# A change to a kernel

A Trainium2 kernel in raw Bass. Each change is traced through the code before it is run; then its result is given, and at the end why.

## The inputs

From the reference program:

~~~python
D_MODEL = 2048
BATCH = 1
SEQ = 256
DEPTH = 1
CHUNK = 64
MIX_WIDTH = D_MODEL
GLA_HEADS = 4
GLA_DV = MIX_WIDTH // 2 // GLA_HEADS
GLA_DK = GLA_DV // 2
GLA_GATE_RANK = 16
GLA_TAU = 16.0
RET_HEADS = 4
RET_DV = MIX_WIDTH // 2 // RET_HEADS
RET_DK = RET_DV
ROPE_BASE = 10000.0
PEER_HEADS = 8
PEER_NKEYS = 128
PEER_N = PEER_NKEYS * PEER_NKEYS
PEER_QDIM = 256
PEER_TOPK = 16
PEER_TOKEN_BLOCK = 128
LN_EPS = 1e-5
DEEPNORM_ALPHA = (2 * DEPTH) ** 0.25
DEEPNORM_BETA = (8 * DEPTH) ** -0.25
PROJ_SIZES = (GLA_HEADS * GLA_DK, GLA_HEADS * GLA_DK, GLA_HEADS * GLA_DV, GLA_HEADS * GLA_DV, GLA_GATE_RANK,
              RET_HEADS * RET_DK, RET_HEADS * RET_DK, RET_HEADS * RET_DV, RET_HEADS * RET_DV)
PROJ_COLS = sum(PROJ_SIZES)
VALUE_SLOTS = (2, 7)
kernel_name = "hybrid_gla_retention_peer_block"
_drawn_inputs = setup_inputs
def setup_inputs(seed: int = 0) -> dict:
    key = jax.random.key(seed)
    ks = jax.random.split(key, 16)
    f32 = jnp.float32
    def nrm(k, shape, scale):
        return jax.random.normal(k, shape, f32) * scale
    col_scale = jnp.concatenate([jnp.full((n,), DEEPNORM_BETA if i in VALUE_SLOTS else 1.0, f32)
                                 for i, n in enumerate(PROJ_SIZES)])
    return {
        "x": nrm(ks[0], (BATCH, SEQ, D_MODEL), 1.0),
        "w_in": nrm(ks[1], (DEPTH, D_MODEL, PROJ_COLS), D_MODEL ** -0.5) * col_scale,
        "w_gla_gate_up": nrm(ks[2], (DEPTH, GLA_GATE_RANK, GLA_HEADS * GLA_DK), GLA_GATE_RANK ** -0.5),
        "b_gla_gate": nrm(ks[3], (DEPTH, GLA_HEADS * GLA_DK), 0.1),
        "gla_norm_g": 1.0 + nrm(ks[4], (DEPTH, GLA_HEADS * GLA_DV), 0.02),
        "ret_norm_g": 1.0 + nrm(ks[5], (DEPTH, RET_HEADS * RET_DV), 0.02),
        "w_out": nrm(ks[6], (DEPTH, MIX_WIDTH, D_MODEL), MIX_WIDTH ** -0.5 * DEEPNORM_BETA),
        "ln1_g": 1.0 + nrm(ks[7], (DEPTH, D_MODEL), 0.02),
        "ln1_b": nrm(ks[8], (DEPTH, D_MODEL), 0.02),
        "w_peer_q": nrm(ks[9], (DEPTH, D_MODEL, PEER_HEADS * PEER_QDIM), D_MODEL ** -0.5),
        "peer_subkeys": nrm(ks[10], (DEPTH, PEER_HEADS, 2, PEER_NKEYS, PEER_QDIM // 2), (PEER_QDIM // 2) ** -0.5),
        "peer_u": nrm(ks[11], (DEPTH, PEER_N, D_MODEL), D_MODEL ** -0.5),
        "peer_v": nrm(ks[12], (DEPTH, PEER_N, D_MODEL), DEEPNORM_BETA),
        "ln2_g": 1.0 + nrm(ks[13], (DEPTH, D_MODEL), 0.02),
        "ln2_b": nrm(ks[14], (DEPTH, D_MODEL), 0.02),
    }
def setup_inputs(seed=0):
    import zlib
    import numpy as np
    out = dict(_drawn_inputs(seed))
    spreads = {}
    factors = {'gla_norm_g': 3.24, 'ret_norm_g': 3.302, 'ln2_g': 2.781, 'ln2_b': 2.788}
    for name, (base, spread) in spreads.items():
        noise = np.random.default_rng([zlib.crc32(name.encode()), seed]).standard_normal(out[name].shape)
        drawn = base * np.exp(spread * noise) if base else spread * noise
        out[name] = jnp.asarray(drawn.astype(out[name].dtype))
    for name, factor in factors.items():
        out[name] = (out[name] * factor).astype(out[name].dtype)
    return out
~~~

## The kernel

This version passes the check below. Parts that the changes do not touch are left out, as marked.

~~~python
import numpy as np
from contextlib import ExitStack
import concourse.bass as bass
from concourse import mybir
F32 = mybir.dt.float32
F32R = mybir.dt.float32r
U32 = mybir.dt.uint32
ALU = mybir.AluOpType
ACT = mybir.ActivationFunctionType
AX = mybir.AxisListType
P = 128
T, D = 256, 2048
TT, KT = T // P, D // P
CH = 64
NCH = T // CH
GH, GDK, GDV = 4, 128, 256
RH, RDK, RDV = 4, 256, 256
RANK = 16
PH, NK, TOPK = 8, 128, 16
COL = 512
EPS = 1e-5
ALPHA = 2 ** 0.25
LOW = -3.0e38
GQ, GV, GLR = 0, 1024, 3072
RQ, RV = GLR + RANK, GLR + RANK + 2048
U_PICK, U_TURN, U_SPREAD = 25, 51, 64
UR = 6
U_UNROLL = 72
A_END, V_END, B_END, O_END, Q_END = 6, 10, 14, 18, 22
STEPS = 8
VRING = 8
LEAD = 3
RING, HI_RING = 8, 4
LEVELS = 6
LOG_GAMMA = np.log(1.0 - 2.0 ** (-5.0 - np.arange(RH, dtype=np.float32))).astype(np.float32)
KEEP = {"ident": P, "iota": P}
MIX = {"cos": T, "sin": T, "scan": T, "masks": (LEVELS + 1) * P, "decay": 3 * RH * P}
def constants():
# ... lines 39 to 56 left out
def build(nc, x, w_in, w_up, b_gate, gla_g, ret_g, w_out, ln1_g, ln1_b, w_q, subkeys, peer_u, peer_v,
          ln2_g, ln2_b, keep_c, mix_c, out):
    ctx = ExitStack()
    with ctx:
        sem = lambda name: ctx.enter_context(nc.semaphore(name))
        base = -(-nc.sbuf_base // 64) * 64
        K = 1024
        def at(name, off, shape, dt=F32):
            return nc.alloc_sbuf_tensor_at(name, shape, dt, offset=base + off)
        BIG, HT, WRK, CST = 0, 128 * K, 160 * K, 200 * K
# ... lines 67 to 101 left out
        cand = at("cand", BIG + 96 * K, [P, TT * PH, TOPK * TOPK])
        vals = at("vals", BIG + 112 * K, [P, TT, 2 * PH, TOPK])
        idx_u = at("idx_u", BIG + 114 * K, [P, TT, 2 * PH, TOPK], U32)
        idx_f = at("idx_f", BIG + 116 * K, [P, TT, PH, 2, TOPK])
        tops = at("tops", BIG + 118 * K, [P, TT * PH, TOPK])
        sel_u = at("sel_u", BIG + 119 * K, [P, TT * PH, TOPK], U32)
        sel_ab = at("sel_ab", BIG + 120 * K, [P, 2, TT * PH, TOPK], U32)
        sel_f = at("sel_f", BIG + 122 * K, [P, 2, TT * PH, TOPK])
        ijg = at("ijg", BIG + 124 * K, [P, 3, TT, P])
        u_raw = at("u_raw", WRK, [P, 2, 4 * COL])
        u_t = at("u_t", WRK + 16 * K, [P, UR, 4 * P])
        u_lo = at("u_lo", WRK + 16 * K, [P, UR, 4 * P], F32R)
        u_hi = at("u_hi", WRK + 28 * K, [P, UR, 4 * P], F32R)
        hot_j = at("hot_j", CST, [P, 4, P])
        hot_i = at("hot_i", CST + 2560, [P, 4, P])
        pick_ig = at("pick_ig", CST + 4608, [P, 2, T])
        cross_sb = [at("cross_early", CST + 2560, [P, T]), at("cross_late", CST + 6656, [P, T])]
        HALF = D // 2
        v_raw = at("v_raw", WRK, [P, VRING, HALF])
# ... lines 121 to 129 left out
        h1_dram = nc.dram_tensor("h1_dram", [T, D], F32, kind="Internal").ap()
        def cols(tensor, table, name):
            off = 0
            for k, n in table.items():
                if k == name:
                    return tensor[:, off:off + n]
                off += n
# ... lines 137 to 149 left out
        ps = ctx.enter_context(nc.psum_tensor("ps", [P, 8, 512], F32))
        def bank(i, n=1):
            return ps[:, i:i + n, :].rearrange("p a b -> p (a b)")
# ... lines 153 to 155 left out
        def tile_w(half, il):
            return act_w[:, half, :, bass.ds(il, 1), :].rearrange("p q o t -> p q (o t)")
        def by_four(row):
            return row.rearrange("p (q t) -> p q t", t=4)
        def u_bank(i):
            return bank((0, 1, 7)[i % 3])
        def slot(j, f):
            return (4 * j + f) % UR
        keep_in, mix_in, glrw_in, wup_in = sem("keep_in"), sem("mix_in"), sem("glrw_in"), sem("wup_in")
# ... lines 165 to 170 left out
        logsig_act, b_done, decay_act, decay_d, decay_done = (sem(n) for n in ("logsig_act", "b_done", "decay_act", "decay_d", "decay_done"))
        lvl_diff, lvl_exp, lvl_ready, lvl_mm, lvl_acc = (sem(n) for n in ("lvl_diff", "lvl_exp", "lvl_ready", "lvl_mm", "lvl_acc"))
        far_sb, lvl_free, o_mm, o_norm = sem("far_sb"), sem("lvl_free"), sem("o_mm"), sem("o_norm")
        rot_done, rs_mm, ra_done, ro_mm, ro_norm = (sem(n) for n in ("rot_done", "rs_mm", "ra_done", "ro_mm", "ro_norm"))
        sig_done, stat_done, rstd_done, gains_in = (sem(n) for n in ("sig_done", "stat_done", "rstd_done", "gains_in"))
        x2_in, ln1_in, h1_done, h1_out = sem("x2_in"), sem("ln1_in"), sem("h1_done"), sem("h1_out")
        h1p_done = sem("h1p_done")
        sk_in, sk_mm, sk_sb, score_mm, score_sb = (sem(n) for n in ("sk_in", "sk_mm", "sk_sb", "score_mm", "score_sb"))
        soft_d, soft_e, ijg_done, ijg_mm, ijg_sb = (sem(n) for n in ("soft_d", "soft_e", "ijg_done", "ijg_mm", "ijg_sb"))
        u_in = [sem("u_in0"), sem("u_in1")]
        ut_done, uhi_done, ulo_done, ulo_late, uparts_free, gelu_done, gelu_free = (
            sem(n) for n in ("ut_done", "uhi_done", "ulo_done", "ulo_late", "uparts_free", "gelu_done", "gelu_free"))
        cross_done, u_sum = sem("cross_done"), sem("u_sum")
        iota_done, ones_done, hot_done, spread_mm, spread_free = sem("iota_done"), sem("ones_done"), sem("hot_done"), sem("spread_mm"), sem("spread_free")
        v_in = [sem(f"v_in{i}") for i in range(4)]
        v_hi_done, m_hi_done, v_lo_done, v_free, sum_done = sem("v_hi_done"), sem("m_hi_done"), sem("v_lo_done"), sem("v_free"), sem("sum_done")
        last_in, y_done, out_done = sem("last_in"), sem("y_done"), sem("out_done")
        ln_stat, ln_rstd = sem("ln_stat"), sem("ln_rstd")
        win = w_in[0]
        w_rows = lambda w, k: w[2 * k * P:2 * (k + 1) * P, :].rearrange("(k p) n -> p k n", p=P)
        wq_rows = w_q[0].rearrange("(q f l) n -> q l f n", q=4, f=KT)
        u_rows = peer_u[0].rearrange("(i b l) (q d) -> i q l b d", b=4, l=32, q=4)
        v_rows = peer_v[0].rearrange("(i j) d -> i j d", j=P)
        def raw_count(g):
            return 16 * (g + 1) if not isinstance(g, int) or g < O_END else 16 * O_END + 64 * (g + 1 - O_END)
        def used(g, k=STEPS - 1):
            return RING + STEPS * g + k + 1
        def freed(g):
            return g + 1 if g < A_END - 2 else g + 1 - (A_END - 2)
        block = ctx.enter_context(nc.Block())
        @block.sync
        def _(sp):
            def load_step(g, k, w, col):
                sp.wait_ge(step_free, STEPS * g + k + 1)
                sp.dma_start(raw[:, k, :].rearrange("p (k n) -> p k n", k=2), w_rows(w, k)[:, :, bass.ds(col, COL)]).then_inc(raw_in[k], 16)
            def load(g, w, col):
                for k in range(STEPS):
                    load_step(g, k, w, col)
# ... lines 209 to 246 left out
                    sp.wait_ge(step_free, STEPS * g + k + 1)
                    for q in range(4):
                        sp.dma_start(raw[32 * q:32 * q + 32, k, :].rearrange("p (k n) -> p k n", k=2),
                                     wq_rows[q][:, 2 * k:2 * k + 2, col:col + COL]).then_inc(raw_in[k], 16)
                if g == O_END:
                    sp.wait_ge(h1_done, 8)
                    sp.dma_start(h1_dram.rearrange("(a p) d -> p a d", p=P), y_sb[:]).then_inc(h1_out, 16)
            sp.wait_ge(h1_out, 16)
            sp.wait_ge(tr_lo, 24)
            def load_u(ii, s):
                for q in range(4):
                    sp.dma_start(u_raw[32 * q:32 * q + 32, s, :].rearrange("p (b d) -> p b d", b=4),
                                 u_rows[bass.ds(ii * 2 + s, 1), q].rearrange("i l b d -> l (i b) d")).then_inc(u_in[s], 16)
            load_u(0, 0)
            load_u(0, 1)
            with sp.Fori(1, P // 2) as ii:
                for s in range(2):
                    sp.wait_ge(ut_done, ii * 8 + 4 * s - 4)
                    load_u(ii, s)
            sp.sem_inc(v_free, VRING)
            def load_v(i, s):
                sp.dma_start(v_raw[:, 2 * s:2 * s + 2, :].rearrange("p a b -> p (a b)"), v_rows[bass.ds(i, 1)].rearrange("i j d -> j (i d)")).then_inc(v_in[s], 16)
            for s in range(2):
                sp.wait_ge(ut_done, 4 * (P - 1) + 4 * s)
                load_v(s, s)
            sp.wait_ge(uparts_free, UR + 4 * P)
            for s in range(2, 4):
                load_v(s, s)
            sp.dma_start(h1_again[:], h1_dram.rearrange("(a p) d -> p a d", p=P)).then_inc(last_in, 16)
            sp.wait_ge(spread_mm, P - U_SPREAD)
            sp.dma_start(ln2g_sb[:], ln2_g[0:1, :].to_broadcast([P, D])).then_inc(last_in, 16)
            with sp.Fori(1, P // 4) as ii:
# ... lines 279 to 288 left out
        def act_turn(act, use, c):
            act.wait_ge(tr_done, use * 8 + c + 1)
            act.activation(xT_hi[:, 2 * c:2 * c + 2, :].rearrange("p a b -> p (a b)"), bank(4 + c % 4), ACT.Copy).then_inc(tr_hi, 1)
        @block.scalar
        def _(act):
            def hi_steps(g, ks):
                for k in ks:
                    act.wait_ge(raw_in[k], raw_count(g))
                    act.wait_ge(step_free, used(g, k - HI_RING))
                    act.activation(w_hi[:, k % HI_RING, :], raw[:, k, :], ACT.Copy).then_inc(hi_done, 1)
            def evac_n(g, dst, tile):
                act.wait_ge(step_free, used(g))
                act.activation(dst[:, tile:tile + 4, :], bank(2 * (g % 2), 2).rearrange("p (a b) -> p a b", a=4), ACT.Copy).then_inc(acc_free, 1)
            def evac_t(g):
                act.wait_ge(step_free, used(g))
                act.activation(proj_v[:, :, (g - A_END) * COL:(g - A_END + 1) * COL], ps[:, 2 * (g % 2):2 * (g % 2) + 2, :], ACT.Copy).then_inc(acc_free, 1)
            def gate(g):
                act.wait_ge(step_free, used(g))
                if g > V_END:
                    act.wait_ge(acc_free, freed(g + 1))
                act.activation(sig[:], ps[:, 2 * (g % 2):2 * (g % 2) + 2, :], ACT.Sigmoid).then_inc(sig_done, 1)
            def level_exp(l):
                act.wait_ge(lvl_diff, l + 1)
                act.activation(lvl_e[:], lvl_e[:], ACT.Abs)
                act.drain()
                if l == 0:
                    act.wait_ge(lvl_free, 1)
                act.activation(lvl_x, lvl_e[:].rearrange("p h t -> p (h t)"), ACT.Exp, scale=-1.0).then_inc(lvl_exp, 1)
            def later_turns(g, use, lead=LEAD):
                for k in range(4, STEPS):
                    hi_steps(g, (k,))
                    act_turn(act, use, k - 4 + lead)
                for c in range(4 + lead, 8):
                    act_turn(act, use, c)
# ... lines 323 to 391 left out
            def evac_scores(n):
                act.wait_ge(score_mm, n + 1)
                act.activation(scores[:, :, 4 * n:4 * n + 4, :].rearrange("p a r k -> p a (r k)"), ps[:, 4 + 2 * (n % 2):6 + 2 * (n % 2), :], ACT.Copy).then_inc(score_sb, 1)
            for g in range(O_END + 1, Q_END):
# ... lines 396 to 402 left out
            def u_high(ii, j, fs):
                for f in fs:
                    act.wait_ge(ut_done, ii * 24 + 4 * j + f + 1)
                    act.activation(u_hi[:, slot(j, f), :], u_t[:, slot(j, f), :], ACT.Copy).then_inc(uhi_done, 1)
            def cross(ii, j, late):
                act.wait_ge(uparts_free, ii * 24 + 4 * j + UR + 4)
                act.activation(cross_sb[late][:], u_bank(j)[:, T:2 * T], ACT.Copy).then_inc(cross_done, 1)
            def gelu(ii, j, far):
                act.wait_ge(u_sum, ii * 6 + j + 1)
                z = u_bank(j)[:, 0:T]
                act.activation(z if far else tile_w(0, ii * 6 + j), z if far else by_four(z), ACT.Gelu).then_inc(gelu_done, 1)
            def u_tile(ii, j, late=0, far=False):
                u_high(ii, j, (0, 1))
                cross(ii, j - 2, late)
                u_high(ii, j, (2, 3))
                gelu(ii, j - 2, far)
            def ones(n):
                act.activation(act_w[:, 1, 4 * n:4 * n + 4].rearrange("p q (a i) t -> p (q a) (i t)", i=P // 4), iota.unsqueeze(1).to_broadcast([P, 8, P]),
                               ACT.Copy, bias=1.0, scale=0.0).then_inc(ones_done, 1)
# ... lines 422 to 453 left out
            def v_first(s):
                act.wait_ge(v_in[s], 16)
                act.wait_ge(uparts_free, UR + 4 * (P - 1) + 2 * s + 1)
                act.activation(v_hi[:, 2 * s, :], v_raw[:, 2 * s, :], ACT.Copy).then_inc(v_hi_done, 1)
                act.wait_ge(spread_free, P - U_SPREAD)
                act.activation(by_four(m_hi[:, s, :]), tile_w(0, s), ACT.Copy).then_inc(m_hi_done, 1)
                if s:
                    cross(P // 6, 1, 1)
                    gelu(P // 6, 1, True)
                act.wait_ge(uparts_free, UR + 4 * (P - 1) + 2 * s + 2)
                act.activation(v_hi[:, 2 * s + 1, :], v_raw[:, 2 * s + 1, :], ACT.Copy).then_inc(v_hi_done, 1)
            def v_high(ii, s, half, last=False):
                vh = [v_hi4[:, 2 * s + h, :] if last else v_hi[:, 2 * (s % 2) + h, :] for h in range(2)]
                act.wait_ge(v_in[s], ii * 16 + 16)
                if not last:
                    act.wait_ge(v_free, ii * 8 + 2 * s + 5)
                act.activation(vh[0], v_raw[:, 2 * s, :], ACT.Copy).then_inc(v_hi_done, 1)
                if not last:
                    act.wait_ge(v_free, ii * 8 + 2 * s + 6)
                act.activation(by_four(m_hi4[:, s, :] if last else m_hi[:, s % 2, :]),
                               tile_w(half, ii * 4 + s - P // 2 * half), ACT.Copy).then_inc(m_hi_done, 1)
                act.activation(vh[1], v_raw[:, 2 * s + 1, :], ACT.Copy).then_inc(v_hi_done, 1)
# ... lines 476 to 479 left out
            with act.Fori(1, P // 8) as ii:
                for s in range(4):
                    v_high(ii, s, 0)
            act.wait_ge(gelu_free, P - U_SPREAD)
            with act.Fori(P // 8, P // 4 - 1) as ii:
                for s in range(4):
# ... lines 486 to 488 left out
        def cols_of(y, b):
            return y.rearrange("p (q b m) -> p q b m", q=4, b=4)[:, :, b, :]
        def stat_block(dve, y, c):
            for a in range(TT):
                dve.bn_stats(stat6[:, 4 * a + c, :], y[:, a, c * COL:(c + 1) * COL])
        def norm_scale(dve):
            dve.drain()
            for a in range(TT):
                dve.bn_aggr(mv[:, a, :], stat6[:, 4 * a:4 * a + 4, :])
            dve.drain()
            dve.tensor_scalar(var16[:, 0:TT], mv[:, 0:TT, 1], EPS, None, ALU.add).then_inc(ln_stat, 1)
            dve.wait_ge(ln_rstd, 1)
        def norm_apply(dve, o, gain, shift, a, done):
            dve.scalar_tensor_tensor(o, o, mv[:, a, 0:1], gain, ALU.subtract, ALU.mult)
            dve.drain()
            dve.scalar_tensor_tensor(o, o, rstd[:, a:a + 1], shift, ALU.mult, ALU.add).then_inc(done, 1)
        def turn_lo(dve, use, c):
            dve.wait_ge(tr_hi, use * 8 + c + 1)
            sl = slice(2 * c, 2 * c + 2)
            dve.tensor_tensor(xT_lo[:, sl, :].rearrange("p a b -> p (a b)"), bank(4 + c % 4),
                              xT_hi[:, sl, :].rearrange("p a b -> p (a b)").bitcast(F32), ALU.subtract).then_inc(tr_lo, 1)
        @block.vector
        def _(dve):
# ... lines 512 to 514 left out
            dve.wait_ge(glrw_hi, 1)
            dve.tensor_tensor(glr_lo[:], glr_raw[:], glr_hi[:].bitcast(F32), ALU.subtract).then_inc(glrw_lo, 1)
            dve.wait_ge(logit_done, 1)
            dve.wait_ge(wup_in, 32)
# ... lines 519 to 530 left out
            chunks = lambda t: t[:].rearrange("p h (c n) -> p (h c) n", n=CH)
            dve.tensor_tensor(chunks(lvl_q), chunks(b_cum)[:, :, CH - 1:CH].to_broadcast([P, GH * NCH, CH]), chunks(b_cum), ALU.subtract).then_inc(decay_d, 1)
            gq, gk = proj_n[:, 0:4, :], proj_n[:, 4:8, :]
            dve.wait_ge(acc_free, 2 + 2)
# ... lines 535 to 549 left out
            def gather(n):
                dve.wait_ge(lvl_mm, n + 1)
                s = bank(4 if n else 6, 2).rearrange("p (a b) -> p a b", a=8)
                a8 = a_gla[:].rearrange("p h (a b) -> p (h a) b", b=P)
                if n == 0:
                    dve.tensor_tensor(a8, s, masks[:, LEVELS:LEVELS + 1, :].to_broadcast([P, 8, P]), ALU.mult).then_inc(lvl_free, 1)
                    dve.drain()
                    dve.tensor_copy(a8[0:CH, :, CH:P], bank(4)[0:CH, :].rearrange("p (a b) -> p a b", a=8))
                    dve.tensor_copy(a_far[:].rearrange("p h n -> p (h n)"), bank(5)).then_inc(far_sb, 1)
                else:
                    dve.drain()
                    dve.copy_predicated(a8, masks[:, n - 1:n, :].bitcast(U32).to_broadcast([P, 8, P]), s).then_inc(lvl_acc, 1)
# ... lines 562 to 576 left out
            for l in range(LEVELS):
# ... lines 578 to 580 left out
                if l:
                    dve.wait_ge(lvl_ready, l)
                dve.tensor_tensor(blocks(lvl_e), bb, bb[:, :, m - 1:m].to_broadcast([P, GH * T // (2 * m), 2 * m]), ALU.subtract).then_inc(lvl_diff, 1)
                if l % 2 == 0:
                    rotate(2 + l // 2)
# ... lines 586 to 594 left out
            def head_stats(h):
                for a in range(TT):
                    dve.bn_stats(stat6[:, a * 8 + h, :], both_heads(h % 4)[:, a, :])
            def head_moments(first):
                dve.drain()
                for a in range(TT):
                    for h in range(first, first + 4):
                        n = a * 8 + h
                        dve.bn_aggr(mv[:, n, :], stat6[:, n:n + 1, :])
                dve.drain()
# ... lines 605 to 620 left out
            def ret_norm():
                for h in range(RH):
                    dve.wait_ge(ro_mm, h + 1)
                    head_stats(4 + h)
                head_moments(4)
                dve.tensor_scalar(pairs(var16)[:, :, 4:8], mva[:, :, 4:8, 1], EPS, None, ALU.add).then_inc(stat_done, 1)
                for h in range(RH):
                    c = slice(K + h * RDV, K + (h + 1) * RDV)
                    for a in range(TT):
                        n = a * 8 + 4 + h
                        ins = dve.scalar_tensor_tensor(o_sb[:, a, c], both_heads(h)[:, a, :], mv[:, n, 0:1], gains[:, c], ALU.subtract, ALU.mult)
                    ins.then_inc(ro_norm, 1)
# ... lines 633 to 661 left out
                stat_block(dve, y_sb, g - B_END)
            norm_scale(dve)
            for b in range(4):
                for a in range(TT):
                    norm_apply(dve, cols_of(y_sb[:, a, :], b), cols_of(ln_g[:], b), cols_of(ln_b[:], b), a, h1_done)
                if b:
                    turn_lo(dve, 2, b - 1)
            for c in range(3, 8):
                turn_lo(dve, 2, c)
            def u_quarter(ii, j, f):
                s = j % 2
                if f == 0:
                    dve.wait_ge(u_in[s], ii * 192 + 64 * (j // 2) + 64)
                dve.wait_ge(uparts_free, ii * 24 + 4 * j + f + 1)
                dve.transpose(u_t[:, slot(j, f), :].rearrange("p (f b l) -> p b f l", f=4, b=4),
                              u_raw[:, s, :].rearrange("p (b f l) -> p b f l", b=4, l=32)[:, :, 4 * f:4 * f + 4, :]).then_inc(ut_done, 1)
            def route_best(stage, part):
                a, rows = part // 4, range(4 * (part % 4), 4 * (part % 4) + 4)
                sums = range(2 * part, 2 * part + 2)
                dve.drain()
                if stage == 0:
                    dve.wait_ge(score_sb, part % 4 + 1)
                    for r in rows:
                        dve.max(vals[:, a, r, 0:8], scores[:, a, r, :])
                elif stage == 1:
                    for r in rows:
                        dve.max_index(idx_u[:, a, r, 0:8], vals[:, a, r, 0:8], scores[:, a, r, :])
                        dve.match_replace(scores[:, a, r, :], vals[:, a, r, 0:8], scores[:, a, r, :], LOW)
                elif stage == 2:
                    for r in rows:
                        dve.max(vals[:, a, r, 8:16], scores[:, a, r, :])
                elif stage == 3:
                    v = vals[:, a].rearrange("p (h s) k -> p h s k", s=2)
                    for r in rows:
                        dve.max_index(idx_u[:, a, r, 8:16], vals[:, a, r, 8:16], scores[:, a, r, :])
                    dve.drain()
                    for n in sums:
                        h = n % PH
                        dve.tensor_tensor(cand[:, n, :].rearrange("p (a b) -> p a b", a=TOPK),
                                          v[:, h, 0, :].unsqueeze(2).to_broadcast([P, TOPK, TOPK]),
                                          v[:, h, 1, :].unsqueeze(1).to_broadcast([P, TOPK, TOPK]), ALU.add)
                elif stage == 4:
                    for n in sums:
                        dve.max(tops[:, n, 0:8], cand[:, n, :])
                elif stage == 5:
                    for n in sums:
                        dve.max_index(sel_u[:, n, 0:8], tops[:, n, 0:8], cand[:, n, :])
                        dve.match_replace(cand[:, n, :], tops[:, n, 0:8], cand[:, n, :], LOW)
                elif stage == 6:
                    for n in sums:
                        dve.max(tops[:, n, 8:16], cand[:, n, :])
                else:
                    for n in sums:
                        dve.max_index(sel_u[:, n, 8:16], tops[:, n, 8:16], cand[:, n, :])
            def route_split():
                dve.drain()
                dve.tensor_copy(gmax[:], tops[:, :, 0])
                dve.tensor_copy(idx_f[:].rearrange("p a h s k -> p (a h s k)"), idx_u[:].rearrange("p a r k -> p (a r k)"))
                dve.tensor_scalar(sel_ab[:, 0], sel_u[:], 4, None, ALU.logical_shift_right)
                dve.tensor_scalar(sel_ab[:, 1], sel_u[:], 15, None, ALU.bitwise_and)
                dve.drain()
                dve.tensor_tensor(tops[:], tops[:], gmax[:].unsqueeze(2).to_broadcast([P, TT * PH, TOPK]), ALU.subtract).then_inc(soft_d, 1)
                dve.tensor_copy(sel_f[:], sel_ab[:])
            def route_pick(s, a, stage, part):
# ... lines 726 to 737 left out
            def route_gates():
                dve.wait_ge(soft_e, 1)
                dve.drain()
                dve.tensor_reduce(gmax[:], tops[:], AX.X, ALU.add)
                dve.drain()
                dve.reciprocal(rstd[:], gmax[:])
                dve.drain()
                dve.tensor_tensor(ijg[:, 2].rearrange("p a (h k) -> p (a h) k", k=TOPK), tops[:],
                                  rstd[:].unsqueeze(2).to_broadcast([P, TT * PH, TOPK]), ALU.mult).then_inc(ijg_done, 1)
            def u_late(ii, j):
                r = slot(j, 3)
                dve.wait_ge(uhi_done, ii * 24 + 4 * j + 4)
                dve.tensor_tensor(u_lo[:, r, :], u_t[:, r, :], u_hi[:, r, :].bitcast(F32), ALU.subtract).then_inc(ulo_late, 1)
            for m in range(2):
                for stage in range(8):
                    for a in range(TT):
                        route_best(stage, 4 * a + m)
            def u_add(ii, j, late=0):
                dve.wait_ge(cross_done, ii * 6 + j + 1)
                z = u_bank(j)[:, 0:T]
                dve.tensor_tensor(z, z, cross_sb[late][:], ALU.add).then_inc(u_sum, 1)
            for i in range(U_TURN // 6 * 6):
                for f in range(4):
                    u_quarter(i // 6, i % 6, f)
                    if i and f == 1:
                        u_late(i // 6, i % 6 - 1)
                    if i > 1 and f == 2:
                        u_add(i // 6, i % 6 - 2)
                    if i < 24 and i % 3 < 2 and f % 2:
                        n = i // 3 * 2 + i % 3
                        route_best(n % 8, 4 * (f // 2) + 2 + n // 8)
                    elif U_PICK <= i and f == 1:
                        n = i - U_PICK
                        route_pick(n // 12, n // 6 % 2, n % 3, n // 3 % 2)
                if i == 24:
                    route_split()
                elif i == 30:
                    route_gates()
            route_pick(1, 1, 2, 1)
            with dve.Fori(U_TURN // 6, U_SPREAD // 6) as ii:
                for j in range(6):
                    for f in range(4):
                        u_quarter(ii, j, f)
                        if f == 1:
                            u_late(ii, j - 1)
                        if f == 2:
                            u_add(ii, j - 2, 1)
            for i in range(U_SPREAD // 6 * 6, U_SPREAD):
                for f in range(4):
                    u_quarter(i // 6, i % 6, f)
                    if f == 1:
                        u_late(i // 6, i % 6 - 1)
                    if f == 2:
                        u_add(i // 6, i % 6 - 2, 1)
            def hot_rows(q):
                if not isinstance(q, int) or q:
                    dve.wait_ge(spread_mm, q)
                dve.tensor_tensor(hot_j[:], iota.unsqueeze(1).to_broadcast([P, 4, P]),
                                  bank(4)[:, bass.ds(T + q * 4, 4)].unsqueeze(2).to_broadcast([P, 4, P]), ALU.is_equal)
            def hot_cols(q):
                for k in range(4):
                    t = bass.ds(q * 4 + k, 1)
                    ins = dve.tensor_scalar(hot_i[:, k, :], iota_ps, pick_ig[:, 0, t], pick_ig[:, 1, t], ALU.is_equal, ALU.mult)
                ins.then_inc(hot_done, 1)
            def spread(q, r):
                dve.drain()
                dve.wait_ge(spread_mm, q + 1)
                g4 = act_w[:, :, bass.ds(q, 1)].rearrange("p h q i t -> p h (q i) t")
                dve.tensor_tensor(g4, g4, bank(2 + r).rearrange("p (t h i) -> p h i t", t=4, h=2), ALU.mult).then_inc(spread_free, 1)
            def weigh(ii, j):
                i = ii * 6 + j
                dve.drain()
                dve.wait_ge(gelu_done, i + 1)
                w = tile_w(1, i - P // 2)
                dve.tensor_tensor(w, w, by_four(u_bank(j)[:, 0:T]), ALU.mult).then_inc(gelu_free, 1)
            def u_spread_tile(ii, j, spreads=True, weighs=True):
                q = ii * 6 + j - U_SPREAD
                u_quarter(ii, j, 0)
                if spreads:
                    spread(q - 2, j % 2)
                u_quarter(ii, j, 1)
                if isinstance(q, int) and q == 0:
                    u_late(ii, j - 1)
                if weighs:
                    weigh(ii, j - 3)
                u_quarter(ii, j, 2)
                u_add(ii, j - 2, 1)
                hot_rows(q)
                u_quarter(ii, j, 3)
                hot_cols(q)
            dve.wait_ge(ijg_sb, 1)
            for i in range(U_SPREAD, U_UNROLL):
                if i == U_SPREAD + 2:
                    dve.wait_ge(ones_done, 16)
                    dve.wait_ge(gelu_done, U_SPREAD)
                u_spread_tile(i // 6, i % 6, spreads=i > U_SPREAD + 1, weighs=i > U_SPREAD + 2)
            with dve.Fori(U_UNROLL // 6, P // 6) as ii:
# ... lines 835 to 842 left out
            weigh(P // 6, 0)
            def v_low(ii, s, half, last=False):
                vh = [v_hi4[:, 2 * s + h, :] if last else v_hi[:, 2 * (s % 2) + h, :] for h in range(2)]
                mh, ml = (m_hi4[:, s, :], m_lo4[:, s, :]) if last else (m_hi[:, s % 2, :], m_lo[:, s % 2, :])
                dve.wait_ge(v_hi_done, ii * 8 + 2 * s + 1)
                dve.tensor_tensor(v_lo[:, 2 * s, :], v_raw[:, 2 * s, :], vh[0].bitcast(F32), ALU.subtract)
                dve.wait_ge(m_hi_done, ii * 4 + s + 1)
                dve.tensor_tensor(by_four(ml), tile_w(half, ii * 4 + s - P // 2 * half), by_four(mh.bitcast(F32)), ALU.subtract).then_inc(v_lo_done, 1)
                dve.wait_ge(v_hi_done, ii * 8 + 2 * s + 2)
                dve.tensor_tensor(v_lo[:, 2 * s + 1, :], v_raw[:, 2 * s + 1, :], vh[1].bitcast(F32), ALU.subtract).then_inc(v_lo_done, 1)
            v_low(0, 0, 0)
            u_add(P // 6, 1, 1)
# ... lines 855 to 866 left out
            def last_sum(a, b):
                c = slice(b * COL, (b + 1) * COL)
                dve.scalar_tensor_tensor(h1_again[:, a, c], h1_again[:, a, c], float(ALPHA), bank(4 * a + b), ALU.mult, ALU.add)
            def last_stat(a, b):
                dve.bn_stats(stat6[:, 4 * a + b, :], h1_again[:, a, b * COL:(b + 1) * COL])
            def last_moments(a):
                dve.drain()
                dve.bn_aggr(mv[:, a, :], stat6[:, 4 * a:4 * a + 4, :])
                dve.drain()
                dve.tensor_scalar(var16[:, a:a + 1], mv[:, a:a + 1, 1], EPS, None, ALU.add).then_inc(ln_stat, 1)
            def last_apply(a, b):
                c = slice(b * COL, (b + 1) * COL)
                norm_apply(dve, h1_again[:, a, c], ln2g_sb[:, c], ln2b_sb[:, c], a, y_done)
            def late_bank(b):
                dve.wait_ge(sum_done, 2 + b)
                last_sum(1, b)
                dve.drain()
                last_stat(1, b)
# ... lines 885 to 906 left out
        def _(pool):
            def lo_steps(g, ks):
                for k in ks:
                    pool.wait_ge(hi_done, STEPS * g + k + 1)
                    pool.tensor_tensor(w_lo[:, k, :], raw[:, k, :], w_hi[:, k % HI_RING, :].bitcast(F32), ALU.subtract).then_inc(lo_done, 1)
            def ln_power(n, c):
                pool.wait_ge(ln_stat, n)
                pool.tensor_tensor(rstd[:, c], var16[:, c], power[:, c], ALU.pow).then_inc(ln_rstd, 1)
            def head_power(n):
                pool.wait_ge(stat_done, n + 1)
                half = lambda t: t.rearrange("p (a h) -> p a h", a=TT)[:, :, 4 * n:4 * n + 4]
                pool.tensor_tensor(half(rstd), half(var16), half(power), ALU.pow).then_inc(rstd_done, 1)
            pool.wait_ge(hi_half, 1)
            pool.tensor_tensor(w_lo[:, 0, 0:COL], raw[:, 0, 0:COL], w_hi[:, 0, 0:COL].bitcast(F32), ALU.subtract).then_inc(lo_half, 1)
            pool.wait_ge(hi_done, 1)
            pool.tensor_tensor(w_lo[:, 0, COL:2 * COL], raw[:, 0, COL:2 * COL], w_hi[:, 0, COL:2 * COL].bitcast(F32), ALU.subtract).then_inc(lo_done, 1)
            lo_steps(0, range(1, STEPS))
            with pool.Fori(1, V_END) as g:
# ... lines 925 to 934 left out
            lo_steps(O_END, range(4))
            ln_power(1, slice(0, TT))
            lo_steps(O_END, range(4, STEPS))
            with pool.Fori(O_END + 1, Q_END) as g:
                lo_steps(g, range(STEPS))
            def u_low(ii, n):
                r = n % UR
                pool.wait_ge(uhi_done, ii * 24 + n + 1)
                pool.tensor_tensor(u_lo[:, r, :], u_t[:, r, :], u_hi[:, r, :].bitcast(F32), ALU.subtract).then_inc(ulo_done, 1)
            with pool.Fori(0, U_SPREAD // 6) as ii:
                for n in range(24):
                    if n % 4 < 3:
                        u_low(ii, n)
            for n in range(24):
                if n % 4 < 3 or n >= 4 * (U_SPREAD % 6):
                    u_low(U_SPREAD // 6, n)
            with pool.Fori(U_SPREAD // 6 + 1, P // 6) as ii:
                for n in range(24):
                    u_low(ii, n)
            for n in range(8):
                u_low(P // 6, n)
            for a in range(TT):
                ln_power(2 + a, slice(a, a + 1))
        @block.tensor
        def _(pe):
            by_tile = lambda s, a, k: s[:, a, k * P:(k + 1) * P]
            def turn(src, use, c, ready, n):
                q = use * 8 + c
                pe.wait_ge(ready, n)
                if c >= 4:
                    pe.wait_ge(tr_lo, q - 3)
                for k in range(2):
                    for a in range(TT):
                        o = (k * TT + a) * P
                        ins = pe.transpose(bank(4 + c % 4)[:, o:o + P], by_tile(src, a, 2 * c + k), ident)
                ins.then_inc(tr_done, 1)
            def three(o, lh, ll, rh, rl, start, stop, lint=False):
                pe.matmul(o, lh, rh, start=start, stop=False, skip_group_check=lint)
                pe.matmul(o, lh, rl, start=False, stop=False, skip_group_check=lint)
                return pe.matmul(o, ll, rh, start=False, stop=stop, skip_group_check=lint)
            def acc_wait(g):
                if A_END - 2 <= g < A_END + 2:
                    pe.wait_ge(rot_done, g - (A_END - 2) + 1)
                else:
                    pe.wait_ge(acc_free, freed(g))
# ... lines 980 to 996 left out
            def steps_t(g, ks=range(STEPS)):
                for k in ks:
                    if k == 0:
                        acc_wait(g)
                    pe.wait_ge(lo_done, STEPS * g + k + 1)
                    for kt in (2 * k, 2 * k + 1):
                        c = slice(kt % 2 * COL, (kt % 2 + 1) * COL)
                        for a in range(TT):
                            t = slice(a * P, (a + 1) * P)
                            ins = three(ps[:, 2 * (g % 2) + a, :], xT_hi[:, kt, t], xT_lo[:, kt, t], w_hi[:, k % HI_RING, c], w_lo[:, k, c],
                                        kt == 0, kt == KT - 1)
                    ins.then_inc(step_free, 1)
            def turned_group(g, steps, src, use, ready, lead=LEAD):
                for c in range(lead):
                    turn(src, use, c, *ready(c))
                for k in range(STEPS):
                    pe.wait_ge(tr_lo, 8 * use + k + 1)
                    steps(g, (k,))
                    if k + lead < 8:
                        turn(src, use, k + lead, *ready(k + lead))
# ... lines 1017 to 1033 left out
            def far_scores():
                pe.wait_ge(decay_done, 1)
                for h in range(GH):
                    for a in range(TT):
                        pe.matmul(bank(4)[0:CH, (h * TT + a) * CH:(h * TT + a + 1) * CH], chunk(k_out, h, 2 * a), chunk(q_in, h, 2 * a + 1), start=True, stop=True)
                    for c in range(2):
                        pe.matmul(bank(5)[c * CH:(c + 1) * CH, h * P:(h + 1) * P], chunk(k_out, h, c),
                                  q_far[:, h, 2 - 2 * c:4 - 2 * c, :].rearrange("p c n -> p (c n)"), start=True, stop=True)
# ... lines 1042 to 1062 left out
            def ret_scores(h):
                for b, (keys, queries) in enumerate(((0, 0), (1, 1), (0, 1))):
                    o = ((h % 2) * 3 + b) * P
                    for s in range(2):
                        ins = pe.matmul(bank(4 + 2 * (h // 2), 2)[:, o:o + P], rk[:, h, s, keys * P:(keys + 1) * P],
                                        rq[:, h, s, queries * P:(queries + 1) * P], start=s == 0, stop=s == 1)
                return ins
            def head_out(h, near, far, ret):
                v = [proj_v[:, a, K * ret + h * GDV:K * ret + (h + 1) * GDV] for a in range(TT)]
                o = [bank(4 + h)[:, a * GDV:(a + 1) * GDV] for a in range(TT)]
                pe.matmul(o[0], near(h, 0), v[0], start=True, stop=True)
                pe.matmul(o[1], near(h, 1), v[1], start=True, stop=False)
                return pe.matmul(o[1], far(h), v[0], start=False, stop=True)
            def gla_out(h):
                head_out(h, lambda h, a: head_t(a_gla, h, a), lambda h: a_far[:, h, :], 0).then_inc(o_mm, 1)
            def ret_out(h):
                head_out(h, lambda h, a: a_ret[:, h, a, :], lambda h: a_ret[:, h, 2, :], 1).then_inc(ro_mm, 1)
# ... lines 1080 to 1126 left out
            def query_scores(n):
                pe.wait_ge(acc_free, freed(O_END + n + 2))
                if n >= 2:
                    pe.wait_ge(score_sb, n - 1)
                for a in range(TT):
                    for k in range(4):
                        r = 4 * n + k
                        ins = pe.matmul(bank(4 + 2 * (n % 2) + a)[:, k * NK:(k + 1) * NK], qT[:, r, a * P:(a + 1) * P], skT[:, r, :], start=True, stop=True)
                ins.then_inc(score_mm, 1)
            pe.sem_inc(uparts_free, UR)
            for g in range(O_END + 1, Q_END):
# ... lines 1138 to 1142 left out
            def spread(q, r, first):
                pe.wait_ge(hot_done, q + 1)
                if not first:
                    pe.wait_ge(spread_free, q - 1)
                for k in range(4):
                    ins = pe.matmul(bank(2 + r)[:, k * P:(k + 1) * P], hot_j[:, k, :], hot_i[:, k, :], start=True, stop=True)
                ins.then_inc(spread_mm, 1)
            def u_tile(ii, j, begun=True, spreads=False, first=False, weighed=True):
                i = ii * 6 + j
                if spreads and weighed:
                    pe.wait_ge(gelu_free, i - U_SPREAD - 2)
                elif begun:
                    pe.wait_ge(gelu_done, i - 2)
                acc = u_bank(j)
                for f in range(4):
                    if spreads and f == 1:
                        spread(i - U_SPREAD, j % 2, first)
                    if spreads:
                        pe.wait_ge(ulo_done, ii * 24 + 4 * j + f + 1 - U_SPREAD)
                    elif f < 3:
                        pe.wait_ge(ulo_done, ii * 18 + 3 * j + f + 1)
                    else:
                        pe.wait_ge(ulo_late, ii * 6 + j + 1)
                    r = slot(j, f)
                    for k in range(4):
                        c = slice(k * P, (k + 1) * P)
                        kt = 4 * f + k
                        pe.matmul(acc, u_hi[:, r, c], xT[:, :, kt, :], start=kt == 0, stop=False)
                        ins = pe.matmul(acc[:, 0:T], u_lo[:, r, c], xT_hi[:, kt, :], start=False, stop=kt == KT - 1)
                    ins.then_inc(uparts_free, 1)
            u_tile(0, 0, begun=False)
            query_scores(3)
# ... lines 1175 to 1197 left out
            for j in range(2):
                u_tile(P // 6, j, spreads=True)
            def v_products(s, h, a, start=False, last=False, stop=False, cs=range(2)):
                t = slice(a * P, (a + 1) * P)
                mh, ml = (m_hi4[:, s, t], m_lo4[:, s, t]) if last else (m_hi[:, s % 2, t], m_lo[:, s % 2, t])
                vh, vl = v_hi4[:, 2 * s + h, :] if last else v_hi[:, 2 * (s % 2) + h, :], v_lo[:, 2 * s + h, :]
                for p, (m, v) in enumerate(((mh, vh), (mh, vl), (ml, vh))):
                    for c in cs:
                        ins = pe.matmul(bank(4 * a + 2 * h + c), m, v[:, c * 512:(c + 1) * 512], start=start and p == 0, stop=stop and p == 2)
                return ins
            def v_begin():
                pe.wait_ge(gelu_free, P - U_SPREAD - 2)
                for a in (1, 0):
                    if a == 0:
                        pe.wait_ge(gelu_free, P - U_SPREAD)
                    for h in range(2):
                        if a:
                            pe.wait_ge(v_lo_done, h + 1)
                        ins = v_products(0, h, a, start=True)
                        if a == 0:
                            ins.then_inc(v_free, 1)
            def v_tile(i, s):
                for h in range(2):
                    pe.wait_ge(v_lo_done, 2 * i + h + 1)
                    for a in range(TT):
                        ins = v_products(s, h, a)
                    ins.then_inc(v_free, 1)
            pe.wait_ge(spread_free, P - U_SPREAD)
            v_begin()
            for i in range(1, 4):
# ... lines 1228 to 1240 left out
_INS = ["x", "w_in", "w_gla_gate_up", "b_gla_gate", "gla_norm_g", "ret_norm_g", "w_out", "ln1_g", "ln1_b",
        "w_peer_q", "peer_subkeys", "peer_u", "peer_v", "ln2_g", "ln2_b"]
def kernel(**inputs):
# ... lines 1244 to 1248 left out
    for name, a in [(n, inputs[n]) for n in _INS] + [("keep_c", keep_c), ("mix_c", mix_c)]:
        a = np.ascontiguousarray(a)
        arrays[f"in_{name}"] = a
        args.append(nc.dram_tensor(f"in_{name}", a.shape, mybir.dt.from_np(a.dtype), kind="ExternalInput").ap())
    args.append(nc.dram_tensor("out_0", (1, T, D), F32, kind="ExternalOutput").ap())
# ... lines 1254 to 1257 left out
~~~

## The check

Each version is built for the chip and then run in the instruction-level simulator with its race detector on. The run must end, and the outputs must be finite and agree with the reference within bounds. A version can fail by a data race, a semaphore race, a deadlock, NaN or inf, wrong values, a read of memory that it has not written, or a refusal by the build. The simulator fills memory that was never written with NaN and refuses most reads of bytes that still belong to an earlier tile.

## Change 1, to the kernel above

~~~diff
--- before.py
+++ after.py
@@ -26,6 +26,7 @@
 U_PICK, U_TURN, U_SPREAD = 25, 51, 64
 UR = 6
 U_UNROLL = 72
+U_TWO = 48
 A_END, V_END, B_END, O_END, Q_END = 6, 10, 14, 18, 22
 STEPS = 8
 VRING = 8
@@ -108,7 +109,7 @@
         sel_ab = at("sel_ab", BIG + 120 * K, [P, 2, TT * PH, TOPK], U32)
         sel_f = at("sel_f", BIG + 122 * K, [P, 2, TT * PH, TOPK])
         ijg = at("ijg", BIG + 124 * K, [P, 3, TT, P])
-        u_raw = at("u_raw", WRK, [P, 2, 4 * COL])
+        u_raw = [at(f"u_raw{s}", off, [P, 4 * COL]) for s, off in enumerate((WRK, WRK + 8 * K, BIG + 64 * K))]
         u_t = at("u_t", WRK + 16 * K, [P, UR, 4 * P])
         u_lo = at("u_lo", WRK + 16 * K, [P, UR, 4 * P], F32R)
         u_hi = at("u_hi", WRK + 28 * K, [P, UR, 4 * P], F32R)
@@ -177,9 +178,9 @@
         h1p_done = sem("h1p_done")
         sk_in, sk_mm, sk_sb, score_mm, score_sb = (sem(n) for n in ("sk_in", "sk_mm", "sk_sb", "score_mm", "score_sb"))
         soft_d, soft_e, ijg_done, ijg_mm, ijg_sb = (sem(n) for n in ("soft_d", "soft_e", "ijg_done", "ijg_mm", "ijg_sb"))
-        u_in = [sem("u_in0"), sem("u_in1")]
-        ut_done, uhi_done, ulo_done, ulo_late, uparts_free, gelu_done, gelu_free = (
-            sem(n) for n in ("ut_done", "uhi_done", "ulo_done", "ulo_late", "uparts_free", "gelu_done", "gelu_free"))
+        u_in = [sem(f"u_in{s}") for s in range(3)]
+        ut_done, uhi_done, ulo_done, uparts_free, gelu_done, gelu_free = (
+            sem(n) for n in ("ut_done", "uhi_done", "ulo_done", "uparts_free", "gelu_done", "gelu_free"))
         cross_done, u_sum = sem("cross_done"), sem("u_sum")
         iota_done, ones_done, hot_done, spread_mm, spread_free = sem("iota_done"), sem("ones_done"), sem("hot_done"), sem("spread_mm"), sem("spread_free")
         v_in = [sem(f"v_in{i}") for i in range(4)]
@@ -253,16 +254,24 @@
                     sp.dma_start(h1_dram.rearrange("(a p) d -> p a d", p=P), y_sb[:]).then_inc(h1_out, 16)
             sp.wait_ge(h1_out, 16)
             sp.wait_ge(tr_lo, 24)
-            def load_u(ii, s):
+            def load_u(i, s):
                 for q in range(4):
-                    sp.dma_start(u_raw[32 * q:32 * q + 32, s, :].rearrange("p (b d) -> p b d", b=4),
-                                 u_rows[bass.ds(ii * 2 + s, 1), q].rearrange("i l b d -> l (i b) d")).then_inc(u_in[s], 16)
+                    sp.dma_start(u_raw[s][32 * q:32 * q + 32, :].rearrange("p (b d) -> p b d", b=4),
+                                 u_rows[bass.ds(i, 1), q].rearrange("i l b d -> l (i b) d")).then_inc(u_in[s], 16)
             load_u(0, 0)
-            load_u(0, 1)
-            with sp.Fori(1, P // 2) as ii:
+            load_u(1, 1)
+            for i in range(2, 6):
+                sp.wait_ge(ut_done, 4 * i - 4)
+                load_u(i, i % 2)
+            sp.wait_ge(score_mm, 4)
+            with sp.Fori(2, U_TWO // 3) as ii:
+                for s in range(3):
+                    sp.wait_ge(ut_done, ii * 12 + 4 * s - 8)
+                    load_u(ii * 3 + s, s)
+            with sp.Fori(U_TWO // 2, P // 2) as ii:
                 for s in range(2):
                     sp.wait_ge(ut_done, ii * 8 + 4 * s - 4)
-                    load_u(ii, s)
+                    load_u(ii * 2 + s, s)
             sp.sem_inc(v_free, VRING)
             def load_v(i, s):
                 sp.dma_start(v_raw[:, 2 * s:2 * s + 2, :].rearrange("p a b -> p (a b)"), v_rows[bass.ds(i, 1)].rearrange("i j d -> j (i d)")).then_inc(v_in[s], 16)
@@ -668,13 +677,19 @@
                     turn_lo(dve, 2, b - 1)
             for c in range(3, 8):
                 turn_lo(dve, 2, c)
-            def u_quarter(ii, j, f):
-                s = j % 2
+            def u_quarter(ii, j, f, three=False):
+                s = j % 3 if three else j % 2
                 if f == 0:
-                    dve.wait_ge(u_in[s], ii * 192 + 64 * (j // 2) + 64)
+                    if three:
+                        before = 2 * (ii - 1) + j // 3 + 3 * (s < 2)
+                    elif isinstance(ii, int) and ii == 0:
+                        before = j // 2
+                    else:
+                        before = (ii - U_TWO // 6) * 3 + j // 2 + 3 + (U_TWO - 6) // 3
+                    dve.wait_ge(u_in[s], before * 64 + 64)
                 dve.wait_ge(uparts_free, ii * 24 + 4 * j + f + 1)
                 dve.transpose(u_t[:, slot(j, f), :].rearrange("p (f b l) -> p b f l", f=4, b=4),
-                              u_raw[:, s, :].rearrange("p (b f l) -> p b f l", b=4, l=32)[:, :, 4 * f:4 * f + 4, :]).then_inc(ut_done, 1)
+                              u_raw[s][:].rearrange("p (b f l) -> p b f l", b=4, l=32)[:, :, 4 * f:4 * f + 4, :]).then_inc(ut_done, 1)
             def route_best(stage, part):
                 a, rows = part // 4, range(4 * (part % 4), 4 * (part % 4) + 4)
                 sums = range(2 * part, 2 * part + 2)
@@ -744,10 +759,6 @@
                 dve.drain()
                 dve.tensor_tensor(ijg[:, 2].rearrange("p a (h k) -> p (a h) k", k=TOPK), tops[:],
                                   rstd[:].unsqueeze(2).to_broadcast([P, TT * PH, TOPK]), ALU.mult).then_inc(ijg_done, 1)
-            def u_late(ii, j):
-                r = slot(j, 3)
-                dve.wait_ge(uhi_done, ii * 24 + 4 * j + 4)
-                dve.tensor_tensor(u_lo[:, r, :], u_t[:, r, :], u_hi[:, r, :].bitcast(F32), ALU.subtract).then_inc(ulo_late, 1)
             for m in range(2):
                 for stage in range(8):
                     for a in range(TT):
@@ -758,9 +769,7 @@
                 dve.tensor_tensor(z, z, cross_sb[late][:], ALU.add).then_inc(u_sum, 1)
             for i in range(U_TURN // 6 * 6):
                 for f in range(4):
-                    u_quarter(i // 6, i % 6, f)
-                    if i and f == 1:
-                        u_late(i // 6, i % 6 - 1)
+                    u_quarter(i // 6, i % 6, f, three=6 <= i < U_TWO)
                     if i > 1 and f == 2:
                         u_add(i // 6, i % 6 - 2)
                     if i < 24 and i % 3 < 2 and f % 2:
@@ -778,15 +787,11 @@
                 for j in range(6):
                     for f in range(4):
                         u_quarter(ii, j, f)
-                        if f == 1:
-                            u_late(ii, j - 1)
                         if f == 2:
                             u_add(ii, j - 2, 1)
             for i in range(U_SPREAD // 6 * 6, U_SPREAD):
                 for f in range(4):
                     u_quarter(i // 6, i % 6, f)
-                    if f == 1:
-                        u_late(i // 6, i % 6 - 1)
                     if f == 2:
                         u_add(i // 6, i % 6 - 2, 1)
             def hot_rows(q):
@@ -816,8 +821,6 @@
                 if spreads:
                     spread(q - 2, j % 2)
                 u_quarter(ii, j, 1)
-                if isinstance(q, int) and q == 0:
-                    u_late(ii, j - 1)
                 if weighs:
                     weigh(ii, j - 3)
                 u_quarter(ii, j, 2)
@@ -941,14 +944,7 @@
                 r = n % UR
                 pool.wait_ge(uhi_done, ii * 24 + n + 1)
                 pool.tensor_tensor(u_lo[:, r, :], u_t[:, r, :], u_hi[:, r, :].bitcast(F32), ALU.subtract).then_inc(ulo_done, 1)
-            with pool.Fori(0, U_SPREAD // 6) as ii:
-                for n in range(24):
-                    if n % 4 < 3:
-                        u_low(ii, n)
-            for n in range(24):
-                if n % 4 < 3 or n >= 4 * (U_SPREAD % 6):
-                    u_low(U_SPREAD // 6, n)
-            with pool.Fori(U_SPREAD // 6 + 1, P // 6) as ii:
+            with pool.Fori(0, P // 6) as ii:
                 for n in range(24):
                     u_low(ii, n)
             for n in range(8):
@@ -1157,12 +1153,7 @@
                 for f in range(4):
                     if spreads and f == 1:
                         spread(i - U_SPREAD, j % 2, first)
-                    if spreads:
-                        pe.wait_ge(ulo_done, ii * 24 + 4 * j + f + 1 - U_SPREAD)
-                    elif f < 3:
-                        pe.wait_ge(ulo_done, ii * 18 + 3 * j + f + 1)
-                    else:
-                        pe.wait_ge(ulo_late, ii * 6 + j + 1)
+                    pe.wait_ge(ulo_done, ii * 24 + 4 * j + f + 1)
                     r = slot(j, f)
                     for k in range(4):
                         c = slice(k * P, (k + 1) * P)
~~~

### Trace

1. The diff, in order.
 - `U_TWO = 48` is new.
 - `u_raw` becomes three tensors of [P, 2048] fp32, 8 KiB each, at WRK, WRK+8K and BIG+64K.
 - `u_in` grows to three semaphores; `ulo_late` is dropped.
 - SP: `load_u(i, s)` takes a tile number. Tiles 0..5 use slot i%2, tiles 6..47 slot i%3 after `wait_ge(score_mm, 4)`, tiles 48..127 slot i%2.
 - DVE: `u_quarter` gets a `three` flag and new `u_in` thresholds. `u_late` and its calls go.
 - Pool: `u_low` covers all 24 quarters of each group and the 8 of the tail.
 - PE: one `ulo_done` wait replaces three.

2. Placement of the slots. WRK..WRK+16K is the old pair, so u_t at WRK+16K is untouched. The third slot is BIG+64K..72K. The printed neighbours in BIG begin at `cand`, BIG+96K. Buffers below that are declared in omitted lines, so their addresses are not known here. `act_w` is also declared there, and the calls of `ones` are omitted too. The last tile in slot 2 is 47; whether `ones` follows it cannot be read. No verdict rests on this point.

3. Do the `u_in` thresholds match the loads?
 - Slot 0 receives tiles 0, 2, 4, then 6, 9, ..., 45, which is 14 more, then 48. Each load gives 4 DMAs × 16 = 64.
 - Tile 4: before = 2, wait 192, the third load.
 - Tile 6 (ii=1, j=0): 0+0+3 = 3, wait 256, the fourth load.
 - Tile 48 (ii=8, j=0): 0+0+3+42//3 = 17, and 3+14 loads precede it.
 - Tile 8 (slot 2): before = 0. Tile 47 (ii=7, j=5): 12+1 = 13, the fourteenth load in slot 2.
 As plain totals these all agree.

4. Slot reuse on SP, prologue. Tile i in 2..5 waits `ut_done >= 4*i - 4`, which means tiles 0..i-2 are transposed. The previous user of slot i%2 is tile i-2. Tile 4 waits 12 (tiles 0..2), tile 5 waits 16 (tiles 0..3). Both are covered.

5. Slot reuse inside the three-slot loop: `sp.wait_ge(ut_done, ii * 12 + 4 * s - 8)` with i = 3·ii+s is 4i-8, so tiles 0..i-3 are transposed.
 - Middle trip, i=30: wait 112, tiles 0..27 done; the slot's last user was 27. Covered.
 - i=9: wait 28, tiles 0..6 done; last user 6. Covered.
 - i=8: slot 2 has no earlier tile.
 - i=7: slot 1, wait 20, tiles 0..4 done. The last user of slot 1 is not tile 4 but tile 5, because the prologue used i%2. Finishing tile 5 needs 24.
 - i=6: slot 0, wait 16, tiles 0..3 done. The last user of slot 0 is tile 4, and finishing it needs 20.
 The wait for tile 6 has the same value as the wait already passed for tile 5, so it adds no ordering.

6. Does `sp.wait_ge(score_mm, 4)` supply the missing order for tile 6? PE increments it for the fourth time in `query_scores(3)`, which is issued straight after `u_tile(0, 0, begun=False)`. DVE starts tile 4 with `wait_ge(uparts_free, 17)`. That semaphore begins at UR = 6, so 11 quarters must have been consumed, which puts PE in tile 2. The score products are therefore already behind PE before tile 4 can be transposed at all. In fact `ut_done` = 16 itself needs uparts_free 16, ten quarters, also after `query_scores(3)`. The score wait gives no order towards tile 4.

7. Does any other line order load 6 after tile 4's reads? Between `load_u(5, 1)` and `load_u(6, 0)` SP has only the two waits above. DVE's tile 4 quarters read `u_raw[0]` after `u_in[0] >= 192` and increment `ut_done` to 17..20. SP never waits for those values before load 6. The four DMAs of load 6 thus write all of slot 0 while DVE is at or before the first quarter of tile 4. Load 7 likewise overwrites slot 1 with `ut_done` at 20, before tile 5 has been transposed.

8. Consequence for the DMAs themselves. Load 4 was issued at `ut_done` 12; `ut_done` 16 says only that tile 3 is done, not that load 4 landed. The Trainium skill's DMA page states that two DMAs on one queue are not ordered in their writes, and that only the full completion semaphore says the data has landed. So loads 4 and 6 can also write slot 0 unordered. Both increment `u_in[0]`, so tile 4's wait for 192 can be filled partly by load 6. This semaphore race has the same cause, while the unordered write against tile 4's transpose needs no late landing of load 4.

9. Transition back to two slots. Fori(24, 64): tile 48 waits 188, tiles 0..46 done; slot 0's last user was 45. Tile 49 waits 192; slot 1's last user was 46. Tile 50 waits 196, tiles 0..48. All closed.

10. Removal of `u_late`. Pool now runs `u_low` for n = 0..23 in groups 0..20 and then n = 0..7 with ii = 21, so `ulo_done` reaches 24·ii+4j+f+1 exactly as PE waits. `u_low` waits `uhi_done` for the same quarter, and DVE's next transpose into the row waits `uparts_free`, which PE raises after reading u_lo. No deadlock appears, and all operands are in SBUF, as GpSimd requires.

11. Weighing. The thresholds in step 3, the exit in step 9 and the Pool takeover hold. The entry to the three-slot phase does not: tiles 6 and 7 are loaded one tile too early into slots still holding tiles 4 and 5. This is independent of the schedule, since nothing orders DMA write and DVE read. The forecast is that the race detector reports conflicting accesses to `u_raw0`; the shared `u_in[0]` count is the second candidate.

Verdict before the run: it fails with a data race (chance of passing: 4 in 100).

### Result

The version failed with a data race.

~~~text
RaceCondition: Single-core race (core 0)
WRITE(u_raw0_95) without proper synchronization with prior op READ(u_raw0_95) which is DVE instruction #374, but this WRITE is only synchronized with DVE instructions through #369. The current op is SDMA packets on HWDGE queue of SP (qSPDynamicHW) engines 0,1,2,3,4,5,6,7,8,9,10,11,12,13,14,15 (#313 on engine 0).
Prior Instruction I-3176 : DVE StreamTranspose wait:S[uparts_free]>=17 out=[dt.float32@u_t_98_set+2048:[[3072, 128], [32, 4], [128, 4], [1, 32]]] in=[dt.float32@u_raw0_95_set:[[2048, 128], [512, 4], [1, 128]]]  update:S[ut_done]++1
Current Instruction I-661 :  SP DMACopy out=[dt.float32@u_raw0_95_set:[[2048, 32], [512, 4], [1, 512]], R64[SP_bcreg0_lo:SP_bcreg0_hi]] in=[dt.float32@in_peer_u_set:R[SP_tmp_659][[2048, 32], [65536, 4], [1, 512]], R64[SP_bcreg0_lo:SP_bcreg0_hi]] queue=qSPDynamicHW mode=Copy oob_is_err=True cce_op=AluOpType.bypass single_packet=False ant_dge_precooked=True  update:S[u_in0]+=16
~~~

## Trying a fix

Step 5 found this. The prior READ is tile 4's first transpose: `uparts_free` >= 17 and `u_t` offset 2048 both give quarter 16, row 4. The WRITE is load 6 into `u_raw0`, issued at `ut_done` 16; tile 6 needs 20, tile 7 needs 24.

~~~diff
--- before.py
+++ after.py
@@ -265,4 +265,5 @@
                 load_u(i, i % 2)
             sp.wait_ge(score_mm, 4)
+            sp.wait_ge(ut_done, 24)
             with sp.Fori(2, U_TWO // 3) as ii:
                 for s in range(3):
~~~

With `ut_done` at 24, tiles 0..5 are transposed before load 6, so slots 0 and 1 are free and tile 4's `u_in[0]` wait precedes load 6's increments. No deadlock should follow: tiles 0..5 need only loads already issued. From tile 8 on, the loop's own waits suffice. The remaining risk is the third slot at BIG+64K, whose neighbours and the calls of `ones` stand on omitted lines. Chance of passing: 83 in 100.

The patched version passed the check.

The pass confirms that the missing order at the entry to three slots was the fault; the patched version was not run on a chip. The added `sp.wait_ge(ut_done, 24)` cures it with more order than needed: load 6 needs only 20, so its overlap with tile 5's transposes is given up. Load 7 needs the 24, and load 8 already waits for 24 by the loop's own formula. Peeling tiles 6 to 8, the loop's first trip, out of the loop with a wait of 20 for load 6 and 24 for load 7 would keep it.

## Why change 1 failed

A load's overwrite must wait for the slot's last reader on another engine; here the code's semaphore counts decide this. Before the change every load from tile 2 on waited for the tile two before it, and two slots made that the slot's last user throughout.

A chip run is open to harm (not run): the Trainium skill's DMA page says that DMA engines do not wait on semaphores and that any such wait happens on the issuing sequencer, so with SP's wait too low tile 4's transpose could read rows of tile 6.

The trace in hindsight. The forecast was right, by the true cause. Step 5 decided it, and step 6 rightly ruled out the score wait. The thresholds of steps 3 and 9 recount correctly.

Step 7 is false in "while DVE is at or before the first quarter of tile 4": a `wait_ge` of 16 bounds DVE only from below, so that is the earliest moment, not the certain one. The same holds for its sentence on load 7, "with `ut_done` at 20, before tile 5 has been transposed": 20 is only the lower bound.

Step 8's second fault, load 6 filling tile 4's wait for 192, is real by the code, though no run reported it. The patched version lacks it, because `ut_done` 24 lies after that wait, and after tile 5's wait on `u_in[1]` too.

Step 2 left the placement at BIG+64K open on left-out lines; the patched version keeps it and passed, which settles it for the simulator.

To carry over. When a buffer ring changes its slot count mid-stream, list the last user of each slot for the first trips after the switch, and check that each reload's wait covers that user rather than the one the steady-state formula assumes.
